# A change to a kernel

A Trainium2 kernel in raw Bass. Each change is traced through the code before it is run; then its result is given, and at the end why.

## The inputs

From the reference program:

~~~python
D_MODEL = 1024
BATCH = 1
SEQ = 1024
DEPTH = 1
BRANCH_WIDTH = D_MODEL // 2
N_BRANCHES = 3
GM_CHUNK = 128
GM_GROUPS = 8
GM_GROUP_DIM = BRANCH_WIDTH // GM_GROUPS
DN_HEADS = 4
DN_HEAD_DIM = BRANCH_WIDTH // DN_HEADS
DN_CHUNK = 64
CONV_WIDTH = 4
SB_HEADS = 8
SB_HEAD_DIM = BRANCH_WIDTH // SB_HEADS
SB_BLOCK = 128
D_FF = 4 * D_MODEL
NORM_EPS = 1e-6
PROJ_SIZES = (BRANCH_WIDTH, BRANCH_WIDTH, BRANCH_WIDTH, BRANCH_WIDTH, BRANCH_WIDTH, BRANCH_WIDTH, DN_HEADS, DN_HEADS, BRANCH_WIDTH, BRANCH_WIDTH, BRANCH_WIDTH, N_BRANCHES * D_MODEL)
P_IN = 9 * BRANCH_WIDTH + 2 * DN_HEADS + N_BRANCHES * D_MODEL
kernel_name = "hybrid_gated_gmlp_deltanet_stickbreaking"
_drawn_inputs = setup_inputs
def setup_inputs(seed: int = 0) -> dict:
    key = jax.random.key(seed)
    ks = jax.random.split(key, 16)
    f32 = jnp.float32
    nrm = lambda k, shp: jax.random.normal(k, shp, f32)
    x = nrm(ks[0], (BATCH, SEQ, D_MODEL))
    norm_g = 1.0 + 0.05 * nrm(ks[1], (DEPTH, 4, D_MODEL))
    w_in = nrm(ks[2], (DEPTH, D_MODEL, P_IN)) * D_MODEL ** -0.5
    b_in = 0.01 * nrm(ks[3], (DEPTH, P_IN))
    sgu_ln_g = 1.0 + 0.05 * nrm(ks[4], (DEPTH, BRANCH_WIDTH))
    sgu_ln_b = 0.01 * nrm(ks[5], (DEPTH, BRANCH_WIDTH))
    w_spatial = nrm(ks[6], (DEPTH, GM_GROUPS, GM_CHUNK, GM_CHUNK)) * GM_CHUNK ** -0.5
    b_spatial = 1.0 + 0.05 * nrm(ks[7], (DEPTH, GM_GROUPS, GM_CHUNK))
    conv_w = nrm(ks[8], (DEPTH, CONV_WIDTH, 3 * BRANCH_WIDTH)) * CONV_WIDTH ** -0.5
    a_log = jnp.log(jax.random.uniform(ks[9], (DEPTH, DN_HEADS), f32, 1.0, 16.0))
    dt = jnp.exp(jax.random.uniform(ks[10], (DEPTH, DN_HEADS), f32, float(np.log(1e-3)), float(np.log(1e-1))))
    dt_bias = dt + jnp.log(-jnp.expm1(-dt))
    dn_norm_g = 1.0 + 0.05 * nrm(ks[11], (DEPTH, DN_HEAD_DIM))
    w_branch = nrm(ks[12], (DEPTH, N_BRANCHES, BRANCH_WIDTH, D_MODEL)) * BRANCH_WIDTH ** -0.5
    w_out = nrm(ks[13], (DEPTH, D_MODEL, D_MODEL)) * D_MODEL ** -0.5
    w_ff1 = nrm(ks[14], (DEPTH, D_MODEL, D_FF)) * D_MODEL ** -0.5
    w_ff2 = nrm(ks[15], (DEPTH, D_FF, D_MODEL)) * D_FF ** -0.5
    return {"x": x, "norm_g": norm_g, "w_in": w_in, "b_in": b_in,
            "sgu_ln_g": sgu_ln_g, "sgu_ln_b": sgu_ln_b, "w_spatial": w_spatial, "b_spatial": b_spatial,
            "conv_w": conv_w, "a_log": a_log, "dt_bias": dt_bias, "dn_norm_g": dn_norm_g,
            "w_branch": w_branch, "w_out": w_out, "w_ff1": w_ff1, "w_ff2": w_ff2}
def setup_inputs(seed=0):
    import zlib
    import numpy as np
    out = dict(_drawn_inputs(seed))
    spreads = {}
    factors = {'b_in': 4.605, 'sgu_ln_g': 4.056, 'sgu_ln_b': 8.0, 'b_spatial': 2.834, 'dn_norm_g': 2.815}
    for name, (base, spread) in spreads.items():
        noise = np.random.default_rng([zlib.crc32(name.encode()), seed]).standard_normal(out[name].shape)
        drawn = base * np.exp(spread * noise) if base else spread * noise
        out[name] = jnp.asarray(drawn.astype(out[name].dtype))
    for name, factor in factors.items():
        out[name] = (out[name] * factor).astype(out[name].dtype)
    return out
~~~

## The kernel

This version passes the check below. Parts that the changes do not touch are left out, as marked.

~~~python
import concourse.bass as bass
from concourse import mybir
from contextlib import ExitStack
import numpy as np
P = 128
D = 1024
S = 1024
KT = D // P
HALF = 512
BW = 512
EPS = 1e-6
NCH = S // P
# ... lines 13 to 21 left out
N_ST = 12
# ... lines 23 to 45 left out
def hybrid_decoder_layer(nc, xT, w_stream, w_bd, w_spT, cols_in, consts_in, outT):
# ... lines 47 to 53 left out
    fT = nc.dram_tensor("hidden", (KT, P, S), f32, kind="Internal").ap()
    qT = nc.dram_tensor("hidden_quarters", (7, 16, P, HALF), f32, kind="Internal").ap()
# ... lines 56 to 62 left out
    with top:
# ... lines 64 to 266 left out
        f_sqr, f_hr, f_lr = sem("f_sqr"), sem("f_hr"), sem("f_lr")
        e_sq, e_added, e_total, e_ln, e_root = (sem(n) for n in ("e_sq", "e_added", "e_total", "e_ln", "e_root"))
        st_mm, st_hi, st_lo, st_sum, st_copy, st_add, st_f = z_ready, b_ready, keep_ready, p_ready, turned, av_done, a_ready
        MM0, HI0, LO0, SUM0, COPY0, ADD0, F0 = 96, 96, 96, 96, 96, 1 + 48, 96
        t_scl, t_sum, t_hi, t_lo = dn_scan_mm, dn_scan_ev, g_turned, g_bias
        TSCL0, TSUM0, THI0, TLO0 = 64, 60, 8, 8
        f_st, FST0 = [at_loaded, vT_loaded], (128, 64)
        q_st, Q0 = dn_b, 24
        h_sum, HSUM0 = g_scaled, 4
        r_ld, RLD0 = [dn_loaded, dn_z, dn_rows, gu_load], (192, 64, 128, 32)
        w_ld, WLD0 = [raw_loaded[0], yc_ld[0], raw_loaded[1], yc_ld[1]], (16 * 64, 16, 16 * 64, 16)
        old_ld, old_st, OLD0, old_sum, OLDSUM0 = yc_ld[2], yc_ld[3], 16, masks_set, 7
# ... lines 279 to 404 left out
        class Beside:
            def __init__(self, n0, weights, funcs):
                self.n0, self.funcs, self.slot, self.at, self.sum = n0, funcs, 0, 0, 0.0
                self.weights, self.total, self.split = weights, 32 * len(funcs), 0
            def steps(self):
# ... lines 410 to 412 left out
                out = range(self.at, end)
                self.at = end
# ... lines 415 to 432 left out
        def dve_beside(dve, b, lag=0):
            b.steps()
            end = b.at if b.at == b.total else b.at - lag
            while 16 * b.split + 16 <= end:
# ... lines 437 to 488 left out
        for m in range(N_ST):
            SEQ += ([(m + 1, 1)] if m + 1 < N_ST else []) + [(m, 4), (m, 3)]
            SEQ += [(m + 1, p) for p in (2, 6, 5, 7)] if m + 1 < N_ST else []
# ... lines 492 to 506 left out
        QP = {1: 0, 2: 1, 3: 2, 4: 3, 5: 4, 6: 5, 7: 6}
# ... lines 508 to 520 left out
        SUM_OF = {c: SUM0 + 4 * N_ST + 1 + sum(x[0] in (5, 6, 7, 3) for x in CH[:c]) for c in range(N_CH) if CH[c][0] in (5, 6, 7, 3)}
        PHASES = (1, 2, 5, 6, 7, 4, 3)
        U0 = {p: 16 * i for i, p in enumerate(PHASES)}
        LAST_USE = {2: -1, 5: 12, 6: 28, 7: 56, 4: 60, 3: 76}
        HALVES, LOADED, NEEDS = {}, {}, {}
        at, users, counts = 0, [None] * 4, list(WLD0)
        for c, (p, np_, kq) in enumerate(CH):
            wide = 2 if p in (5, 7, 3) else 1
            at += at % 2 if wide == 2 else 0
            HALVES[c] = [(at + j) % 4 for j in range(wide)]
# ... lines 531 to 537 left out
            at += wide
# ... lines 539 to 554 left out
        def cell(p, kq, lower):
# ... lines 556 to 558 left out
            return a[:, 4 * (kq % 2):4 * (kq % 2) + 4, half_of(kq // 2)]
# ... lines 560 to 563 left out
        FRONT = {(N_ST - 1, 2): [0, 1], (N_ST - 1, 6): [2, 3, 4, 5], (N_ST - 1, 7): [6, 7], (N_ST - 1, 4): [8]}
        PREP = {0: [9], 1: [10, 11, 12], 2: [13, 14, 15]}
# ... lines 566 to 574 left out
        LO_SLOT = {u: c for c, us in PREP.items() for u in us}
        def ring(u):
            h = 2 + u % 2 if u >= 96 else u % 4
            at = f_t[h][:] if h < 2 else mixed_half(7, h - 2) if u < 16 else sum_x1[:, HALF * (h - 2):HALF * (h - 2) + HALF]
            n = RLD0[h] + 16 * (u // 4 + 1 if u < 96 else 24 + (u - 96) // 2 + 1)
            return at, h, n
        def ring_before(u):
            return u - (2 if u >= 96 else 4)
# ... lines 583 to 590 left out
        def half_of(hf):
            return slice(HALF * hf, HALF * hf + HALF)
        def half_pass(n0):
            return [(b, n0 + b // 2, b % 2) for b in range(8)]
        def half_product(pe, n, s, hf, a_hi, a_lo, fills, ready=None):
            pe.wait_ge(lo_ready[s], n + 1)
            pe.wait_ge(bank_read[s], 1 + fills)
            t = half_of(hf)
# ... lines 599 to 605 left out
        def total_of(pe, hf, squares, added, total):
            pe.wait_ge(*added)
            nc.tensor.matmul(d_bank[hf][:], ones[:], squares[:, half_of(hf)], start=True, stop=True).then_inc(total, 1)
        def inverse_norm(act, hf, out, total, ln, root):
            act.wait_ge(total, hf + 1)
            nc.scalar.activation(out[:, half_of(hf)], d_bank[hf][:], ACT.Ln, scale=1.0 / D, bias=eps).then_inc(ln, 1)
            act.wait_ge(ln, hf + 1)
            nc.scalar.activation(out[:, half_of(hf)], out[:, half_of(hf)], ACT.Exp, scale=-0.5).then_inc(root, 1)
        block = top.enter_context(nc.Block())
        @block.sync
        def _(sp):
# ... lines 617 to 632 left out
            for one in (*stored, dn_yst, *dn_taken, *y_stored, at_read, av_done, ml_ready, f_lr):
# ... lines 634 to 663 left out
            def store_y(i, T):
                sp.wait_ge(av_read, 2 + 8 * i + (4 if T else 8))
                sp.dma_start(yT[8 + i, :, half_of(T)], a_y[:, half_of(T)]).then_inc(y_stored[T], 16)
# ... lines 667 to 766 left out
            def load_x(r):
                hf, q = divmod(r, 4)
                t = half_of(hf)
                sp.dma_start(x_fin[:, 2 * q:2 * q + 2, t], xT[2 * q:2 * q + 2, :, t].rearrange("k p s -> p k s")).then_inc(x_ld[r], 16)
            def load_x1(r):
                hf, q = divmod(r, 4)
                t = half_of(hf)
# ... lines 774 to 782 left out
            def store_hidden(e, row, hf):
                sp.wait_ge(f_sqr, e + 1)
                sp.dma_start(fT[row, :, half_of(hf)], f_t[e % 2][:]).then_inc(f_st[e % 2], 16)
# ... lines 786 to 797 left out
            def store_event(m, c):
                sp.wait_ge(f_sqr, 16 + 4 * m + EVENTS[c])
                sp.dma_start(qT[QP[QUARTERS[c]], 4 + m], place(m, c)).then_inc(q_st[m % 2], 16)
            def store_sum(m, c):
                sp.wait_ge(h_sum, HSUM0 + 4 * m + SUMS[c])
                sp.dma_start(qT[QP[QUARTERS[c]], 4 + m], place(m, c)).then_inc(q_st[m % 2], 16)
            def load_old(t):
                if t:
                    sp.wait_ge(old_st, OLD0 + 64 * t)
                else:
                    for v in range(2):
                        sp.wait_ge(f_st[v], FST0[v] + 16 * 8)
                    sp.wait_ge(t_lo, TLO0 + 16)
                for h, (row, hf) in enumerate(((t, 0), (t, 1), (4 + t, 0), (4 + t, 1))):
                    sp.dma_start(ring(h)[0], fT[row, :, half_of(hf)]).then_inc(old_ld, 16)
            def store_old(t):
                sp.wait_ge(old_sum, OLDSUM0 + 4 * t + 4)
                for h, p in enumerate((5, 7, 4, 6)):
                    sp.dma_start(qT[QP[p], t], ring(h)[0]).then_inc(old_st, 16)
            def load_quarter(u):
                p, j = PHASES[u // 16], u % 16
                at, h, n = ring(u)
                if u < 4:
                    sp.wait_ge(old_st, OLD0 + 64 * 4)
                else:
                    if u in (18, 19):
                        sp.wait_ge(st_f, F0 + 4 * N_ST)
                    sp.wait_ge(f_lr, 1 + ring_before(u) + 1)
                if u in (14, 15):
                    sp.wait_ge(q_st[u % 2], Q0 + 16 * (42 if u == 14 else 38))
                if u == 47:
                    sp.wait_ge(q_st[1], Q0 + 16 * 42)
                source = qT[QP[p], j] if j >= 4 or p in (5, 6, 7, 4) else fT[j if p == 1 else 4 + j, :, half_of(1 if p == 3 else 0)]
                sp.dma_start(at, source).then_inc(r_ld[h], 16)
            def load_raw(c):
                p, np_, kq = CH[c]
                if c < 4:
                    sp.wait_ge(lo_ready[1], PAIR_ST + N_ST)
                    sp.wait_ge(st_sum, SUM0 + 4 * N_ST)
                    sp.wait_ge(lo_ready[0], PAIR_ST + N_ST)
                for x in NEEDS[c]:
                    sp.wait_ge(*((st_sum, SUM_OF[x]) if x in SUM_OF else (c_low, CUP0 + x + 1)))
                w = [w_stream[44 + 8 * kq + np_, s] for s in range(2)]
                k1, k2 = slice(0, HALF), slice(HALF, 2 * HALF)
                if p == 5:
                    sp.dma_start(w_raw[HALVES[c][0] // 2][:], w[1]).then_inc(w_ld[HALVES[c][0]], 16)
                    return
                one = w[0][:, k1] if p in (1, 6, 7) else w[0][:, k2] if p in (2, 3) else w[1][:, k2]
                sp.dma_start(raw_half(HALVES[c][0]), one).then_inc(w_ld[HALVES[c][0]], 16)
                if p == 7:
                    sp.dma_start(raw_half(HALVES[c][1]), w[1][:, k1]).then_inc(w_ld[HALVES[c][1]], 16)
                if p == 3:
                    if (np_, kq) == (0, 0):
                        for v in range(2):
                            sp.wait_ge(f_st[v], FST0[v] + 16 * (8 + 8))
                    sp.dma_start(raw_half(HALVES[c][1]), sT[4 * np_ + kq]).then_inc(w_ld[HALVES[c][1]], 16)
            late = []
            for i in range(len(SEQ) + 2):
                now, late = late, []
                m, p = SEQ[i - 1] if 0 < i <= len(SEQ) else (0, 0)
                if p in EVENT_AT and p != 3:
                    late.append((m, EVENT_AT[p]))
                for one in now:
                    store_event(*one)
                if i == 2:
                    for s in range(2):
                        load_st(1, s)
                if p in (4, 3) and m + 2 < N_ST:
                    load_st(m + 2, 0 if p == 4 else 1)
                if p == 4 and 1 <= m < N_ST - 1:
                    for c in ("t1", "t3", "t2"):
                        store_sum(m - 1, c)
                if p == 3 and 1 <= m < N_ST - 1:
                    store_sum(m - 1, "t4")
                if p == 7 and m % 2 == 1 and m <= 7:
                    load_old((m - 1) // 2)
                if p == 5 and m % 2 == 1 and 3 <= m <= 9:
                    store_old((m - 3) // 2)
                if (m, p) == (N_ST - 2, 3):
                    for c in range(4):
                        load_raw(c)
                    for u in range(4):
                        load_quarter(u)
                if (m, p) == (N_ST - 1, 6):
                    load_quarter(4)
                    load_quarter(5)
                if (m, p) == (N_ST - 1, 5):
                    for u in range(6, 10):
                        load_quarter(u)
                if (m, p) == (N_ST - 1, 7):
                    for c in ("t1", "t3", "t2", "t4"):
                        store_sum(m - 1, c)
# ... lines 890 to 896 stand in the diff
                sp.dma_start(x_end[:, 2 * q:2 * q + 2, t], x1T[2 * q:2 * q + 2, :, t].rearrange("k p s -> p k s")).then_inc(x1_back[r], 16)
            for c in range(-1, N_CH):
# ... lines 899 to 907 stand in the diff
                if x in SUM_OF and CH[x][0] == 6:
                    sp.wait_ge(st_sum, SUM_OF[x])
                    sp.dma_start(sT[4 * CH[x][1] + CH[x][2]], temp(x)).then_inc(f_st[CH[x][2] % 2], 16)
                if c == 96:
                    sp.wait_ge(st_mm, MM0 + 84 + 96)
                    for hf in range(2):
                        sp.wait_ge(x1_st[hf], 16 * KT)
                    for r in range(8):
                        load_x1(r)
            for hf in range(2):
                for k in range(KT):
                    sp.wait_ge(out_ready, KT * hf + k + 1)
                    sp.dma_start(outT[k, :, half_of(hf)], mixed[:, k, half_of(hf)]).then_inc(out_st, 16)
            sp.wait_ge(out_st, 16 * 2 * KT)
        @block.scalar
        def _(act):
            exp_ln_tables()
            act.wait_ge(g_loaded, 16)
            def root0(hf):
                t = slice(HALF * hf, HALF * hf + HALF)
                act.wait_ge(x_ss, hf + 1)
                nc.scalar.activation(rstd0[:, t], d_bank[hf][:], ACT.Ln, scale=1.0 / D, bias=eps).then_inc(x_ln, 1)
                act.wait_ge(x_ln, hf + 1)
                nc.scalar.activation(rstd0[:, t], rstd0[:, t], ACT.Exp, scale=-0.5).then_inc(x_root, 1)
            for hf in range(2):
                t = slice(HALF * hf, HALF * hf + HALF)
                for k in range(KT):
                    if hf == 0 and k in (0, 2, 3):
                        first_hi(act, max(0, k - 2), 1 if k else 0)
                    if (hf, k) == (0, 0):
                        act.wait_ge(x_first, 16)
                    else:
                        act.wait_ge(x_in[4 * hf + k // 2], 16)
                    nc.scalar.activation(pre_hi[:, k, t], x_sb[:, k, t], ACT.Copy, scale=cols[:, V_NORM + k:V_NORM + k + 1]).then_inc(x_hi, 1)
                    if k == 0:
                        nc.scalar.activation(sum0[:, t], x_sb[:, k, t], ACT.Square).then_inc(x_sq, 1)
                    else:
                        c = 7 * hf + k - 1
                        if c >= 2:
                            act.wait_ge(x_sum, c - 1)
                        nc.scalar.activation(sq0[c % 2][:], x_sb[:, k, t], ACT.Square).then_inc(x_sq, 1)
                    if (hf, k) == (0, 0):
                        first_hi(act, 1, 0)
                    if hf and k in (4, 5):
                        split_hi(act, 1, k - 4, free=True)
            act.wait_ge(ones_set, 2)
            root0(0)
            root0(1)
            act.wait_ge(loaded, 32)
            nc.scalar.activation(wbd_parts[:], ident[:, None, :].broadcast_to([P, KT, P]), ACT.Copy, scale=0.0).then_inc(wbd_zero, 1)
            act.wait_ge(wbd_zero, 1)
            nc.scalar.activation(wbd_parts[:, :, 0:8], wbd[:], ACT.Copy).then_inc(small, 1)
            def normal_upper(k):
                act.wait_ge(ht_ready, k + 1)
                nc.scalar.activation(act_hi[:, k, :], h_t[k % 2][:], ACT.Copy).then_inc(ht_hi, 1)
            for hf in range(2):
                for s in range(2):
                    finish_projection(act, 0, s, hf)
            for n in range(1, N_PRE):
                for s in range(2):
                    for hf in range(2):
                        finish_projection(act, n, s, hf)
                        if hf:
                            split_hi(act, n + 1, s)
                        if n < 3:
                            normal_upper(4 * (n - 1) + 2 * s + hf)
            with act.Fori(N_PRE, N_SB - 1) as i:
                for s in range(2):
                    act_block(act, i, s, ACT.Identity)
            act.wait_ge(small, 3)
            nc.scalar.activation(bd_beta[:], bd[:, :, 0:4].rearrange("p n h -> p h n"), ACT.Sigmoid).then_inc(small, 1)
            act.wait_ge(small, 6)
            nc.scalar.activation(bt[2][:], bt[1][:], ACT.Exp).then_inc(small, 1)
            act.wait_ge(small, 7)
            nc.scalar.activation(bt[2][:], bt[2][:], ACT.Ln, bias=1.0).then_inc(small, 1)
            for h in range(4):
                last = nc.scalar.activation(bt[3][:, h, :], cols[:, V_ALOG + h:V_ALOG + h + 1].broadcast_to([P, NCH]), ACT.Exp)
            last.then_inc(small, 1)
            act_block(act, N_SB - 1, 0, ACT.Identity)
            act.wait_ge(small, 12)
# ... lines 988 to 1141 left out
                            gate_sigmoid(act, 12 * i + 2 * q + dd, hf)
                        if (i, q) == (0, 1):
                            if r == 0:
                                for v in range(2):
                                    act.wait_ge(stored[v], 1 + 16 * PAIR_BR)
                            split_yc_hi(act, r)
                    split_hi(act, n + 1, s)
                    if q % 3 == 2:
                        for dd in range(2):
                            d = 4 * i + 2 * (q // 3) + dd
                            act.wait_ge(m_added, 16 * i + 8 * (q // 3) + 6 + 2 * dd)
                            settle(act)
                            nc.scalar.activation(tile_of(act_hi, d), m_acc[:, dd, :], ACT.Copy).then_inc(mh_ready, 1)
            exp_ln_tables()
            def take_x1(hf, k):
                t = half_of(hf)
                c = KT * hf + k
                act.wait_ge(x1_ready, c + 1)
                if c >= 2:
                    act.wait_ge(c_added, 1 + c - 1)
                nc.scalar.activation(c_sq[c % 2][:, 0:HALF], mixed[:, k, t], ACT.Square).then_inc(c_squared, 1)
                nc.scalar.activation(act_hi[:, k, t], mixed[:, k, t], ACT.Copy, scale=cols[:, V_NORM + 16 + k:V_NORM + 17 + k]).then_inc(c_hi, 1)
                act.dma_start(x1T[k, :, t], mixed[:, k, t]).then_inc(x1_st[hf], 16)
            for hf in range(2):
                t = half_of(hf)
                for b, n, s in half_pass(PAIR_OUT + 4 * hf):
                    fill = FILLS_OUT + n - PAIR_OUT
                    act.wait_ge(blk_done[s], n + 1)
                    nc.scalar.activation(mixed[:, b, t], g_bank[s][:], ACT.Copy).then_inc(bank_read[s], 1)
                    split_hi(act, n + 1, s)
                    act.wait_ge(bank_read[s], 1 + fill + 1)
                    if 8 * hf + b >= 2:
                        act.wait_ge(o_added, 1 + 8 * hf + b - 1)
                    nc.scalar.activation(n_sq[s][:], mixed[:, b, t], ACT.Square).then_inc(o_sq, 1)
                    if hf:
                        if b == 0:
                            inverse_norm(act, 0, root_out, o_total, o_ln, o_root)
                        for k in TILES_AT[b]:
                            take_x1(0, k)
            def square_hidden(e):
                act.wait_ge(bank_read[e % 2], 1 + FILLS_OUT + PAIR_FF - PAIR_OUT + e // 2 + 1)
                nc.scalar.activation(f_t[e % 2][:], f_t[e % 2][:], ACT.Square).then_inc(f_sqr, 1)
            def square_event(m, c):
                act.wait_ge(st_f, F0 + 4 * m + EVENTS[c])
                nc.scalar.activation(place(m, c), place(m, c), ACT.Square).then_inc(f_sqr, 1)
            def scaled_x1(k):
                nc.scalar.activation(mixed[:, k, :], mixed[:, k, :], ACT.Copy, scale=cols[:, V_NORM + 16 + k:V_NORM + 17 + k]).then_inc(t_scl, 1)
            def sum_upper(kk, p):
                act.wait_ge(t_sum, TSUM0 + 4 * kk + 4)
                k, t = (kk, half_of(0)) if p == 5 else (kk, half_of(1)) if p == 7 else (kk + 4, half_of(0)) if p == 4 else (kk + 4, half_of(1))
                nc.scalar.activation(quarter(p, 0)[:, kk, :], mixed[:, k, t], ACT.Copy).then_inc(t_hi, 1)
            def later_upper(m, p):
                act.wait_ge(st_sum, SUM0 + 4 * m + {5: 1, 7: 2, 6: 3, 3: 4}[p])
                if m:
                    act.wait_ge(st_mm, MM[m - 1, p])
                elif p == 5:
                    act.wait_ge(blk_done[1], PAIR_ST)
                hi, lo, k = W_OF[p]
                nc.scalar.activation(hi[:, k:k + 4, :], s_t[{5: 0, 7: 1, 6: 2, 3: 0}[p]][:, 0:HALF].rearrange("p (k c) -> p k c", c=P), ACT.Copy).then_inc(st_hi, 1)
            def fourth_upper(m):
                act.wait_ge(raw_loaded[1], 16 * (PAIR_ST + m) + 16)
                act.wait_ge(*((st_mm, MM[m - 1, 4]) if m else (blk_done[1], PAIR_ST)))
                nc.scalar.activation(w_hi[1][:, 4:8, :], w_raw[1][:, HALF:2 * HALF].rearrange("p (k c) -> p k c", c=P), ACT.Copy).then_inc(hi_ready[1], 1)
            def first_upper(m):
                act.wait_ge(raw_loaded[0], 16 * (PAIR_ST + m) + 16)
                act.wait_ge(*((st_mm, MM[m - 1, 2]) if m else (blk_done[0], PAIR_ST)))
                nc.scalar.activation(w_hi[0][:], w_raw[0][:].rearrange("p (k c) -> p k c", k=KT), ACT.Copy).then_inc(hi_ready[0], 1)
            def copy_product(m, p):
                act.wait_ge(st_mm, MM[m, p])
                if m:
                    act.wait_ge(st_add, ADD0 + 3 * (m - 1) + ADDS[{1: "11", 6: "12", 7: "22"}[p]])
                nc.scalar.activation({1: p_first, 6: p_second, 7: p_third}[p], z_bank[m % 2][:], ACT.Copy).then_inc(st_copy, 1)
            def quarter_upper(u):
                p, j = PHASES[u // 16], u % 16
                at, h, n = ring(u)
                act.wait_ge(r_ld[h], n)
                if p == 1:
                    act.wait_ge(st_mm, MM[N_ST - 1, (1, 2, 6, 3)[j // 4]])
                elif p == 2:
                    act.wait_ge(st_mm, MM[N_ST - 1, 3])
# ... lines 1222 to 1227 stand in the diff
                    act.wait_ge(st_sum, SUM_OF[c])
                else:
                    for h, n in LOADED[c]:
                        act.wait_ge(w_ld[h], n)
                nc.scalar.activation(weight_slot(c, 0), weight_source(c).rearrange("p (k c) -> p k c", c=P), ACT.Copy).then_inc(c_up, 1)
            def square_out(i):
                b, hf, slot = SQUARES[i]
                if i == 0:
                    act.wait_ge(f_lr, 1 + 96)
                if i >= 2:
                    act.wait_ge(e_added, 1 + i - 1)
                if hf and b % 2 == 0:
                    act.wait_ge(ev_d, EV0 + 12 + b // 2 + 1)
                elif hf:
                    act.wait_ge(ev_d, EV0 + 12)
                elif b % 2:
                    act.wait_ge(ev_a, EV0 + 8 + b // 2 + 1)
                else:
                    act.wait_ge(ev_d, EV0 + 4)
                nc.scalar.activation(n_sq[i % 2][:], mixed_half(b, hf), ACT.Square).then_inc(e_sq, 1)
            for hf in range(2):
                for b, n, s in half_pass(PAIR_FF + 4 * hf):
                    if b == 0:
                        inverse_norm(act, hf, root_x1, c_total, c_ln, c_root)
                        if hf == 0:
                            inverse_norm(act, 1, root_out, o_total, o_ln, o_root)
                    if hf == 0:
                        for k in TILES_FF1[b]:
                            take_x1(1, k)
                    if n + 1 < PAIR_ST:
                        split_hi(act, n + 1, s)
                    elif b == 6:
                        first_upper(0)
                    square_hidden(8 * hf + b)
                    if hf:
                        if b == 0:
                            act.wait_ge(c_lo, 2 * KT)
                            for v in range(2):
                                act.wait_ge(x1_st[v], 16 * KT)
                        if b < 4:
                            scaled_x1(b)
                            scaled_x1(4 + b)
                        for c in QUARTERS_UP[b]:
                            sum_upper(c // 3, (5, 7, 4)[c % 3])
                        if b == 7:
                            later_upper(0, 6)
            late = []
            for i in range(len(SEQ) + 1):
                now, late = late, []
                m, p = SEQ[i - 1] if i else (0, 0)
                more = m + 1 < N_ST
                if p in COPIES:
                    copy_product(m, p)
                for one in now:
                    square_event(*one)
                if p in EVENT_AT:
                    late.append((m, EVENT_AT[p]))
                if i == 0:
                    for kk in range(4):
                        sum_upper(kk, 6)
                if i == 1:
                    later_upper(0, 5)
                    later_upper(0, 7)
                if i == 2:
                    fourth_upper(0)
                    later_upper(0, 3)
                if p == 6 and more:
                    first_upper(m + 1)
                if p == 5 and more:
                    later_upper(m + 1, 6)
                    later_upper(m + 1, 5)
                if p == 7 and more:
                    later_upper(m + 1, 7)
                if p == 4 and more:
                    fourth_upper(m + 1)
                if p == 3 and more:
                    later_upper(m + 1, 3)
                if (m, p) == (N_ST - 1, 4):
                    chunk_upper(0)
# ... lines 1307 to 1312 stand in the diff
                    act.wait_ge(st_mm, MM0 + 84 + c)
                    if p == 1:
                        act.wait_ge(q_st[0], Q0 + 16 * 42)
                    b, hf = {1: (2 * np_, 0), 5: (2 * np_ + 1, 1), 4: (2 * np_ + 1, 0)}[p]
                    if p == 5 and np_ == 0:
                        act.wait_ge(q_st[1], Q0 + 16 * 42)
                    if p == 4 and np_ == 0:
                        act.wait_ge(c_low, CUP0 + 64)
# ... lines 1321 to 1326 stand in the diff
                    square_event(N_ST - 1, "12")
                for i, (b, hf, slot) in enumerate(SQUARES):
                    if slot == c:
                        square_out(i)
                if c == 99:
                    inverse_norm(act, 0, root_out, e_total, e_ln, e_root)
            square_out(15)
            inverse_norm(act, 1, root_out, e_total, e_ln, e_root)
        @block.tensor
        def _(pe):
            pe.wait_ge(ones_set, 1)
            for n in range(WARM):
                nc.tensor.matmul(c_bank[:, 0:P], ones[:], ones[:], start=True, stop=True)
            def sum0_product(hf):
                t = slice(HALF * hf, HALF * hf + HALF)
                pe.wait_ge(x_sum, 7 * hf + 7)
                nc.tensor.matmul(d_bank[hf][:], ones[:], sum0[:, t], start=True, stop=True).then_inc(x_ss, 1)
            first_banks = (g_bank, z_bank)
            for hf in range(2):
                pe.wait_ge(bank_read[hf], 1)
                t = slice(HALF * hf, HALF * hf + HALF)
                for k in range(KT):
                    for s in range(2):
                        first = hf == 0 and k == 0
                        if first:
                            pe.wait_ge(first_up, s + 1)
                        if (hf, k) == (0, 4):
                            pe.wait_ge(lo_ready[s], 1)
                        if s == 0:
                            pe.wait_ge(x_hi, KT * hf + k + 1)
                        o = first_banks[s][hf][:]
                        nc.tensor.matmul(o, fw_hi[s][:, k, :], pre_hi[:, k, t], start=(k == 0), stop=False)
                        if first and s == 0:
                            for n in range(4):
                                nc.tensor.matmul(c_bank[:, 0:P], ones[:], ones[:], start=True, stop=True)
                        if s == 0:
                            pe.wait_ge(x_lo, KT * hf + k + 1)
                        nc.tensor.matmul(o, fw_hi[s][:, k, :], pre_lo[:, k, t], start=False, stop=False)
                        if first:
                            pe.wait_ge(first_low, s + 1)
                        last = nc.tensor.matmul(o, fw_lo[s][:, k, :], pre_hi[:, k, t], start=False, stop=(k == KT - 1))
                        if k == KT - 1:
                            last.then_inc(half_ready if hf == 0 else blk_done[s], 1)
                sum0_product(hf)
            for s in range(2):
                for hf in range(2):
                    pe.wait_ge(bank_read[hf], 1 + 2 + s)
                    for k in range(KT):
                        product_step(pe, 1, s, hf, k, pre_hi, pre_lo)
            with pe.Fori(2, N_PRE) as i:
                for s in range(2):
                    pe_block(pe, i, s, pre_hi, pre_lo, 0)
            pe.wait_ge(ht_lo, KT)
            pe.wait_ge(small, 2)
            for hf in range(2):
                t = slice(HALF * hf, HALF * hf + HALF)
                for k in range(KT):
                    nc.tensor.matmul(z_bank[hf][:], wbd_parts[:, k, :], act_hi[:, k, t], start=(k == 0), stop=False)
                    last = nc.tensor.matmul(z_bank[hf][:], wbd_parts[:, k, :], act_lo[:, k, t], start=False, stop=(k == KT - 1))
                last.then_inc(bd_mm, 1)
            for s in range(2):
                pe_block(pe, N_SB - 2, s, act_hi, act_lo, 0)
            pe.wait_ge(bdT_ready, 2)
            for n in range(NCH):
                for part in range(2):
                    last = nc.tensor.matmul(c_bank[:, 8 * n:8 * n + 8], bdT[:, P * n:P * n + P], ident[0:16, 8 * part:8 * part + 8],
                                            start=(part == 0), stop=(part == 1))
            last.then_inc(bd_mm, 1)
            pe_block(pe, N_SB - 1, 0, act_hi, act_lo, 0)
            pe.wait_ge(small, 11)
            nc.tensor.matmul(z_bank[1][:, 0:32], up_incl, bd_g[:].rearrange("p h n -> p (h n)"), start=True, stop=True).then_inc(bd_mm, 1)
            product_half(pe, N_SB - 1, 1, 0, act_hi, act_lo, 2 * N_SB - 1)
            pe.wait_ge(small, 14)
            for r, t in enumerate((bd_gc, bd_beta)):
                last = nc.tensor.transpose(c_bank[0:4 * NCH, P * r:P * r + P], t[:].rearrange("p h n -> p (h n)"), ident)
            last.then_inc(bd_mm, 1)
            product_half(pe, N_SB - 1, 1, 1, act_hi, act_lo, 2 * N_SB - 1)
            leave_phase(pe)
            pe.wait_ge(small, 15)
            b = Beside(PAIR_AT, AT_SLOTS, (ACT.Identity,) * 8)
            def scores(X):
                i, x = divmod(X, NBK)
# ... lines 1409 to 1605 left out
            def seventh(m, p):
# ... lines 1607 to 1613 left out
                if p == 1 and m >= 2:
                    pe.wait_ge(st_f, F0 + 4 * (m - 2) + EVENTS["21"])
# ... lines 1616 to 1634 left out
            for c, (p, np_, kq) in enumerate(CH):
                pe.wait_ge(c_low, CUP0 + c + 1)
                if np_ == 0:
                    pe.wait_ge(f_lr, 1 + U0[p] + 4 * kq + 4)
                if kq == 0:
                    if p == 1:
                        pe.wait_ge(*((st_f, F0 + 4 * (8 + np_) + EVENTS["21"]) if np_ >= 2 else (bank_read[np_], 1 + FILLS_F2)))
                    elif p == 2:
                        pe.wait_ge(*((ev_d, EV0 + np_ - 1) if np_ >= 2 else (st_add, ADD0 + 3 * N_ST)))
# ... lines 1644 to 1664 left out
            nc.tensor.matmul(d_bank[1][:], ones[:], sum_sq[:, half_of(1)], start=True, stop=False)
# ... lines 1666 to 1668 left out
        def _(dve):
# ... lines 1670 to 2024 left out
            def scale_out(hf, k):
                if k == 0:
                    dve.wait_ge(o_root, hf + 1)
                nc.vector.scalar_tensor_tensor(mixed[:, k, half_of(hf)], mixed[:, k, half_of(hf)], cols[:, V_NORM + 8 + k:V_NORM + 9 + k],
                                               root_out[:, half_of(hf)], ALU.mult, ALU.mult).then_inc(c_scaled, 1)
            def add_x(hf, k):
                dve.wait_ge(c_scaled, KT * hf + k + 1)
                dve.wait_ge(x_ld[4 * hf + k // 2], 32)
                nc.vector.tensor_tensor(mixed[:, k, half_of(hf)], mixed[:, k, half_of(hf)], x_fin[:, k, half_of(hf)], ALU.add).then_inc(x1_ready, 1)
            def split_x1(hf, k):
                t = half_of(hf)
# ... lines 2036 to 2050 left out
            for hf in range(2):
                t = half_of(hf)
# ... lines 2053 to 2059 left out
            def ff_root(e, hf):
                if e >= 2:
                    dve.wait_ge(f_st[e % 2], FST0[e % 2] + 16 * (e // 2))
                nc.vector.scalar_tensor_tensor(f_t[e % 2][:], g_bank[e % 2][:], 0.0, root_x1[:, half_of(hf)], ALU.max, ALU.mult).then_inc(bank_read[e % 2], 1)
            def sums_x1(kk):
                dve.wait_ge(t_scl, TSCL0 + 2 * kk + 2)
                a, c = mixed[:, kk, half_of(0)], mixed[:, kk, half_of(1)]
                d, e = mixed[:, 4 + kk, half_of(0)], mixed[:, 4 + kk, half_of(1)]
# ... lines 2068 to 2073 left out
            def sum_lower(kk, p):
                dve.wait_ge(t_hi, THI0 + (12 + kk + 1 if p == 6 else 3 * kk + (5, 7, 4).index(p) + 1))
                k, t = (kk, half_of(0)) if p == 5 else (kk, half_of(1)) if p == 7 else (kk + 4, half_of(0)) if p == 4 else (kk + 4, half_of(1))
# ... lines 2077 to 2104 left out
            def hidden(m, c):
                f = place(m, c)
                dve.wait_ge(q_st[m % 2], Q0 + 16 * 7 * (m // 2))
# ... lines 2108 to 2121 left out
                nc.vector.scalar_tensor_tensor(f, whole, 0.0, root_x1[:, half_of(int(c[1]) - 1)], ALU.max, ALU.mult).then_inc(st_f, 1)
            def hidden_sum(m, c):
                if c == "t1":
                    dve.wait_ge(f_sqr, 16 + 4 * m + 4)
                    dve.wait_ge(q_st[m % 2], Q0 + 16 * 7 * (m // 2))
# ... lines 2127 to 2130 left out
            def old_sums(t, half):
                f11, f12, f21, f22 = (ring(h)[0] for h in range(4))
                if half == 0:
                    dve.wait_ge(old_ld, OLD0 + 64 * (t + 1))
# ... lines 2135 to 2142 left out
            def quarter_lower(u):
                p, j = PHASES[u // 16], u % 16
                dve.wait_ge(f_hr, u + 1)
                at, h, n = ring(u)
                nc.vector.tensor_tensor(cell(p, j // 4, 1)[:, j % 4, :], at, cell(p, j // 4, 0)[:, j % 4, :].bitcast(f32), ALU.subtract).then_inc(f_lr, 1)
# ... lines 2148 to 2153 left out
            def chunk_sum(c):
# ... lines 2155 to 2158 left out
                if p == 5:
# ... lines 2160 to 2162 left out
                    elif kq == 0:
                        dve.wait_ge(q_st[1], Q0 + 16 * 42)
                        dve.wait_ge(f_lr, 1 + 16)
# ... lines 2166 to 2168 left out
                if past is None:
                    dve.wait_ge(st_lo, LO0 + 4 * N_ST)
                    dve.wait_ge(st_add, ADD0 + 3 * N_ST)
                else:
                    dve.wait_ge(c_low, CUP0 + past + 1)
                    if CH[past][0] == 6:
                        dve.wait_ge(f_st[kq % 2], FST0[kq % 2] + 16 * (8 + 2 * CH[past][1] + CH[past][2] // 2 + 1))
# ... lines 2176 to 2195 left out
            def scale_end(hf, k):
                nc.vector.scalar_tensor_tensor(mixed[:, k, half_of(hf)], mixed[:, k, half_of(hf)], cols[:, V_NORM + 24 + k:V_NORM + 25 + k],
                                               root_out[:, half_of(hf)], ALU.mult, ALU.mult).then_inc(e_scaled, 1)
            def add_end(hf, k):
                dve.wait_ge(e_scaled, KT * hf + k + 1)
                dve.wait_ge(x1_back[4 * hf + k // 2], 48)
                o = mixed[:, k, half_of(hf)]
                nc.vector.tensor_tensor(o, o, x_end[:, k, half_of(hf)], ALU.add).then_inc(out_ready, 1)
            def add_square(i):
# ... lines 2205 to 2207 left out
                nc.vector.tensor_tensor(sum_sq[:, half_of(hf)], sum_sq[:, half_of(hf)], n_sq[i % 2][:], ALU.add).then_inc(e_added, 1)
# ... lines 2209 to 2228 left out
            for i in range(len(SEQ) + 1):
                m, p = SEQ[i - 1] if i else (0, 0)
                more = m + 1 < N_ST
# ... lines 2232 to 2239 left out
                if p in EVENT_AT:
                    hidden(m, EVENT_AT[p]) if (m, p) != (N_ST - 1, 3) else None
# ... lines 2242 to 2267 left out
                if (m, p) == (N_ST - 1, 5):
                    for c in ("t1", "t3", "t2", "t4"):
                        hidden_sum(m - 1, c)
                if (m, p) == (N_ST - 1, 4):
                    chunk_lower(0)
                    chunk_lower(1)
                for u in FRONT.get((m, p), []):
                    quarter_lower(u)
            for c in range(N_CH):
                if c and CH[c - 1][2] == 3 and CH[c - 1][0] in (2, 6, 7, 3):
                    take_chunk(c - 1)
                if c == 0:
                    hidden(N_ST - 1, "12")
                    dve.wait_ge(st_add, ADD0 + 3 * N_ST)
# ... lines 2282 to 2286 left out
                for u in PREP.get(c, []):
                    quarter_lower(u)
                if 9 <= c < 17 and c % 2:
                    hidden_sum(N_ST - 1, ("t1", "t3", "t2", "t4")[(c - 9) // 2])
# ... lines 2291 to 2385 left out
~~~

## The check

Each version is built for the chip and then run in the instruction-level simulator with its race detector on. The run must end, and the outputs must be finite and agree with the reference within bounds. A version can fail by a data race, a semaphore race, a deadlock, NaN or inf, wrong values, a read of memory that it has not written, or a refusal by the build. The simulator fills memory that was never written with NaN and refuses most reads of bytes that still belong to an earlier tile.

## Change 1, to the kernel above

~~~diff
--- before.py
+++ after.py
@@ -890,7 +890,7 @@
                 if (m, p) == (N_ST - 1, 4):
                     for u in (10, 11):
                         load_quarter(u)
-            last_quarter, last_raw = 11, 3
+            last_raw = 3
             def load_x1(r):
                 hf, q = divmod(r, 4)
                 t = half_of(hf)
@@ -899,9 +899,6 @@
                 while last_raw + 1 < N_CH and last_raw + 1 <= c + 5 and all(used_at(x) <= c for x in NEEDS[last_raw + 1]):
                     last_raw += 1
                     load_raw(last_raw)
-                while last_quarter + 1 < 112 and LO_SLOT.get(ring_before(last_quarter + 1), -1) <= c:
-                    last_quarter += 1
-                    load_quarter(last_quarter)
                 if 9 <= c < 17 and c % 2 == 0:
                     store_sum(N_ST - 1, ("t1", "t3", "t2", "t4")[(c - 10) // 2])
                 x = c + 3
@@ -1222,6 +1219,21 @@
                 else:
                     act.wait_ge(st_mm, MM0 + 84 + LAST_USE[p] + j // 4 + 1)
                 nc.scalar.activation(cell(p, j // 4, 0)[:, j % 4, :], at, ACT.Copy).then_inc(f_hr, 1)
+            def later_quarter(u):
+                p, j = PHASES[u // 16], u % 16
+                at, h, n = ring(u)
+                if u < 4:
+                    act.wait_ge(old_st, OLD0 + 64 * 4)
+                else:
+                    if u in (18, 19):
+                        act.wait_ge(st_f, F0 + 4 * N_ST)
+                    act.wait_ge(f_lr, 1 + ring_before(u) + 1)
+                if u in (14, 15):
+                    act.wait_ge(q_st[u % 2], Q0 + 16 * (42 if u == 14 else 38))
+                if u == 47:
+                    act.wait_ge(q_st[1], Q0 + 16 * 42)
+                source = qT[QP[p], j] if j >= 4 or p in (5, 6, 7, 4) else fT[j if p == 1 else 4 + j, :, half_of(1 if p == 3 else 0)]
+                act.dma_start(at, source).then_inc(r_ld[h], 16)
             def chunk_upper(c):
                 act.wait_ge(st_mm, MM0 + 84 + c - 3 if c >= 4 else MM[N_ST - 1, (1, 2, 5, 4)[c]])
                 if c in SUM_OF:
@@ -1307,6 +1319,9 @@
                     chunk_upper(1)
                 for u in FRONT.get((m, p), []):
                     quarter_upper(u)
+            for v in range(2):
+                act.wait_ge(f_st[v], FST0[v] + 16 * 8)
+            last_quarter = 11
             for c in range(N_CH):
                 if c and CH[c - 1][2] == 3 and CH[c - 1][0] in (1, 5, 4):
                     p, np_, kq = CH[c - 1]
@@ -1321,6 +1336,9 @@
                     nc.scalar.activation(mixed_half(b, hf), chunk_bank(p, np_)[:], ACT.Copy).then_inc(ev_a, 1)
                 if c + 2 < N_CH:
                     chunk_upper(c + 2)
+                while last_quarter + 1 < 112 and LO_SLOT.get(ring_before(last_quarter + 1), -1) < c:
+                    last_quarter += 1
+                    later_quarter(last_quarter)
                 for u in PREP.get(c, []):
                     quarter_upper(u)
                 if c == 1:
~~~

### Trace

1. The hunks in order.
 - Hunk 1 (sync): `last_quarter` is dropped.
 - Hunk 2 (sync): the loop issuing `load_quarter` for u = 12..111 is dropped, with its waits on `f_lr`, `st_f` and `q_st`.
 - Hunk 3 (scalar): `later_quarter(u)` is added. It has the same waits, source (`qT`/`fT`), destination `ring(u)` and increment `r_ld[h]`, issued by the scalar queue.
 - Hunk 4 (scalar): two waits on `f_st[v]` at `FST0[v] + 16 * 8`, and `last_quarter = 11`, before the chunk loop.
 - Hunk 5 (scalar): in the chunk loop, after `chunk_upper(c + 2)` and before `PREP`, a loop issues quarters while `LO_SLOT.get(ring_before(...), -1) < c` (formerly `<= c`).

2. Coverage and names. Sync still issues 0..3, 4, 5, 6..9, and 10, 11. Scalar starts at 12 and stops at 111, so no quarter is lost or doubled. `ring`, `ring_before`, `LO_SLOT`, `PHASES`, `QP` and `RLD0` are defined outside the engine blocks. `act.dma_start` is already used in `take_x1`, and the Trainium skill's DMA page lists ACT as an HWDGE issuer. The operands are DRAM to SBUF with no cast shown. Legal.

3. Can scalar wait in `quarter_upper` for a load that it issues only later?
 - c=0: u=12 has predecessor 8, which is in `FRONT`, so the default -1 < 0 holds and u=12 is issued. u=13 has predecessor 9 in slot 0, and 0 < 0 is false. `PREP[0]` is 9, loaded by sync.
 - c=1: u=13 is issued; u=14 (predecessor 10, slot 1) is not. `PREP[1]` is 10, 11, 12, all issued.
 - c=2: 14 (predecessor 10) and 15 (11) are issued, then 16 waits on 12, whose slot 1 < 2 holds, so 16 is issued too. 17 has predecessor 13 in slot 2 and stops. `PREP[2]` is 13, 14, 15, all issued.
 - c=3: 17, 18 and 19 follow from slot 2.
 
 For later slots the rule needs u and `ring_before(u)` never to share one slot. That means no slot spanning five quarters below 96, or three from 96 on. The lines that fill `PREP` beyond slot 2 are left out. About 96 quarters over fewer than 112 chunks suggests one or two a slot, but this is not printed.

4. Can the added `f_lr` wait close a cycle between scalar and vector?
 - At c=1, `later_quarter(13)` waits `f_lr` >= 1+9+1 = 11. That is `quarter_lower(9)` in vector's slot 0, behind `hidden(N_ST - 1, "12")`. It needs `f_hr` = 10, raised by scalar's `PREP[0]` at c=0.
 - `square_event(N_ST - 1, "12")` is later in scalar's c=1, but it consumes `st_f`; nothing printed in `hidden` waits for that square.
 - In general, scalar at c needs vector's `PREP[c-1]`, whose `f_hr` comes from scalar's c-1. The `f_sqr` needed by `hidden_sum(N_ST - 1, "t1")` at c=9 is raised at scalar's c=1.
 
 The middle of vector's loop is left out. No printed edge makes vector's c-1 need scalar's later part of c.

5. Do the `q_st` waits end? u=14 needs 42 stores on `q_st[0]`: six even m, each with three events and four sums. The last sums, m=10, are issued by sync at (11, 7), before its chunk loop. u=15 needs 38 on `q_st[1]`: 35 from m=1..9 plus three events of m=11. Those are issued by the `late` list before sync's chunk loop, and their squares precede scalar's chunk loop. Both end.

6. Could the sums of m=11 meet the 38 wait in place of an event store? Formerly sync itself waited before issuing those sums; now another engine waits. Sync issues `store_sum(N_ST - 1, "t1")` at c=10 behind `h_sum`, which vector raises at its c=9. Vector's c=2 ran `quarter_lower(15)` behind `f_hr` = 16, which scalar raised after `r_ld` for u=15, whose DMA was issued after the 38 wait. The increment is ordered after the wait, so this is no semaphore race.

7. u=47 needs 42 on `q_st[1]`; the last sum store is at sync's c=16. In the passing code sync waited there itself, ahead of that iteration's `store_sum`, so u=47 could only be reached at c >= 17, giving slot(43) >= 17. Scalar thus reaches it at c >= 18. Sync no longer blocks on quarters, and its stores at 10, 12, 14, 16 need vector's 9, 11, 13, 15. The wait ends.

8. Are other DRAM reads ordered without sync's program order?
 - u=12 and 13 read stores of m=8 and 9. Vector's `hidden` for m=10 and 11 waited `Q0 + 16 * 7 * 5` on each `q_st`, and scalar waited `st_f` from those in `square_event`.
 - For p=2, j=4..15, the 42 and 38 waits at u=14 and 15 suffice.
 - Phases 5, 6, 7 and 4 at j<4 read `store_old` data, while the `old_st` wait sits under `u < 4`, never taken on scalar. Scalar did wait `r_ld` for u=0 in `FRONT`, and sync issued that DMA after `old_st` reached `OLD0 + 64 * 4`. Ordered.
 - `fT` reads are covered by the new `f_st` waits. The later `sT` increments of `f_st` cannot stand in, because sync itself waited for the same eight in `load_old(0)`.

9. Is the ring overwritten too early? u=12 writes slot 0 after `quarter_lower(8)`, which followed scalar's own read through `f_hr`. For u=18 and 19 the slot changes to `sum_x1`, guarded by `st_f` at `F0 + 4 * N_ST`. For u=96 the predecessor is 94, 94 % 4 = 2, the same slot, and `n` is 24 + 1 loads. Only one load per `r_ld[h]` is in flight, so the shared-semaphore warning on the DMA page does not bite, even across the handover from sync's u=8 to scalar's u=12.

10. What did sync lose with the removed waits? `load_raw` keeps its waits on `c_low` or `st_sum`; the `sT` stores wait `st_sum`; the outputs wait `out_ready`. `load_x1` writes `x_end` after `st_mm` at `MM0 + 84 + 96`. With seven phases of 16 chunks, that follows the tensor engine's `f_lr` waits through u=95. The old sync waits ended at predecessor 109, so they never covered the readers of 110 and 111. The placement of `x_end` is left out, but any buffer last used by quarters up to 95 is still ordered.

11. Weighing. No fault follows from printed lines. The riskiest new access is scalar's load of u=15 from `qT` while sync still increments `q_st[1]`. It is closed by `act.wait_ge(q_st[u % 2], Q0 + 16 * (42 if u == 14 else 38))`, together with the `f_hr`/`h_sum` chain that keeps the sums behind it. The remaining risk is a deadlock from an unseen `PREP` slot holding a quarter with its ring predecessor. The forecast is a pass.

Verdict before the run: it passes the check (chance of passing: 85 in 100).

### Result

The version passed the check. It also gave the right result on a Trainium2 chip.

## Why change 1 passed

A near version deadlocked:

~~~text
DeadlockException: Deadlock detected!
simulate(): machine quiescent with 41 timeline(s) still parked — deadlock:
  core 0 I-1105: parked on SemWait { wait: SyncWait { sync_type: semaphore, id: 107, ant_name: Some("lo_ready0"), wait_mode: sem_ge_imm, wait_value: Some(70), wait_reg: None }, receive_overhead_ns: 0 }
  core 0 I-13667: parked on SemWait { wait: SyncWait { sync_type: semaphore, id: 247, ant_name: Some("f_lr"), wait_mode: sem_ge_imm, wait_value: Some(17), wait_reg: None }, receive_overhead_ns: 29 }
[cut]
~~~

From that version to this one:

~~~diff
--- before.py
+++ after.py
@@ -1337,9 +1337,9 @@
                 if c + 2 < N_CH:
                     chunk_upper(c + 2)
-                for u in PREP.get(c, []):
-                    quarter_upper(u)
                 while last_quarter + 1 < 112 and LO_SLOT.get(ring_before(last_quarter + 1), -1) < c:
                     last_quarter += 1
                     later_quarter(last_quarter)
+                for u in PREP.get(c, []):
+                    quarter_upper(u)
                 if c == 1:
                     square_event(N_ST - 1, "12")
~~~

The easiest place to break is scalar's third trip. `PREP[2]` is 13, 14, 15, and scalar now issues those loads itself. `quarter_upper(14)` waits `r_ld[h]` for quarter 14. Its ring predecessor 10 stands in slot 1, so under `< c` the load goes out first at c=2.

In this version the `while` loop stands ahead of `for u in PREP.get(c, []):`, so quarters 14, 15 and 16 are issued before `quarter_upper(13)`. The deciding rule comes from the code: one engine's stream must issue a load before it waits for it.

In the near version `PREP` came first. By the code, 13 was issued at c=1 and passed, but `quarter_upper(14)` then waited for a `dma_start` standing behind it on the same engine. `f_hr` stops at 14, so `f_lr` stops at 1 + 14 = 15. The message shows I-13667 parked on `f_lr` at 17, which is 1 + 16: likely tensor's wait for kq 3 of phase 1. Vector raises `f_lr` itself and stands earlier, in `quarter_lower(14)`, at `dve.wait_ge(f_hr, u + 1)`. The printed part does not show scalar's own `r_ld` wait, nor what holds I-1105 on `lo_ready0`.

In the kernel before the change, sync issued these loads on its own stream, under `<= c`.

The trace in hindsight. Step 3 decided it: at c=2 it has "14 (predecessor 10) and 15 (11) are issued" before `PREP[2]`, which is the order the near version lacked. Recounted: 1+9+1 = 11 for u=13; 6 × 7 = 42 and 35 + 3 = 38 stores; 24 + 1 loads for u=96.

Step 3 left the `PREP` slots beyond 2 open, and step 4 the middle of vector's loop; the run completed, which settles both doubts about a deadlock. Step 10 rested on the unprinted placement of `x_end` and contents of `CH`; the simulator's pass shows no race there.

To carry over. When DMA issue moves onto the engine that also waits for those DMAs, walk the first trips of its loop and check that each load is issued ahead of the wait for it in that engine's own stream, with the changed loop bound counted in.
